# A change to a kernel

A Trainium2 kernel in raw Bass. Each change is traced through the code before it is run; then its result is given, and at the end why.

## The inputs

From the reference program:

~~~python
D_MODEL = 1024
BATCH = 1
SEQ = 256
DEPTH = 2
D_FF = 2816
EPS = 1e-6
NSA_HEADS = 8
NSA_KV_GROUPS = 2
HEAD_DIM = 64
NSA_WIDTH = NSA_HEADS * HEAD_DIM
KV_WIDTH = NSA_KV_GROUPS * HEAD_DIM
CMP_BLOCK = 32
CMP_STRIDE = 16
CMP_HIDDEN = 128
SLC_BLOCK = 64
RATIO = SLC_BLOCK // CMP_STRIDE
SLC_TOP_N = 16
WINDOW = 512
Q_BLOCK = 128
FORCE_BONUS = 1e4
CONV_WIDTH = 512
CONV_K = 3
IN_SIZES = (NSA_WIDTH, 3 * NSA_HEADS, KV_WIDTH, KV_WIDTH, KV_WIDTH, KV_WIDTH,
            KV_WIDTH, KV_WIDTH, CONV_WIDTH, CONV_WIDTH, CONV_WIDTH)
IN_COLS = sum(IN_SIZES)
IN_SPLITS = tuple(int(s) for s in np.cumsum(IN_SIZES)[:-1])
MIX_OUT = NSA_WIDTH + CONV_WIDTH
RWKV_HEAD = 64
RWKV_HEADS = D_MODEL // RWKV_HEAD
DECAY_LORA = 64
AAA_LORA = 64
GATE_LORA = 128
LNX_EPS = 64e-5
DEPTH_2 = 1
MEM_LEN = 256
SSD_HEADS = 16
SSD_HEAD_DIM = 64
SSD_INNER = SSD_HEADS * SSD_HEAD_DIM
SSD_GROUPS = 4
SSD_STATE = 128
SSD_CONV = 4
SSD_CHUNK = 128
ATT_HEADS = 16
ATT_HEAD_DIM = 64
KV_RANK = 256
def setup_inputs(seed=0):
    out = dict(first_inputs(seed))
    for name, value in second_inputs(seed + 1).items():
        if name != "x":
            out[name + "_2"] = value
    for name, value in third_inputs(seed + 2).items():
        if name != "x":
            out[name + "_3"] = value
    return out
def setup_inputs(seed=0):
    import zlib
    import numpy as np
    out = dict(_drawn_inputs(seed))
    spreads = {}
    factors = {'gla_b_gate_3': 3.42, 'gla_norm_3': 35.028, 'kv_norm_3': 23.006, 'swa_sinks_3': 64.0}
    for name, (base, spread) in spreads.items():
        noise = np.random.default_rng([zlib.crc32(name.encode()), seed]).standard_normal(out[name].shape)
        drawn = base * np.exp(spread * noise) if base else spread * noise
        out[name] = __import__('jax').numpy.asarray(drawn.astype(out[name].dtype))
    for name, factor in factors.items():
        out[name] = (out[name] * factor).astype(out[name].dtype)
    return out
~~~

## The kernel

This version passes the check below. Parts that the changes do not touch are left out, as marked.

~~~python
import itertools
from contextlib import ExitStack
import numpy as np
import concourse.bass as bass
from concourse import mybir
P = 128
D = 1024
FF = 2816
NF = FF // P
T1 = 256
T3 = 272
NPAR = 2
# ... lines 13 to 17 left out
ALPHA = 2.0 ** 0.25
# ... lines 19 to 25 left out
    at, out = 0, {}
# ... lines 27 to 46 left out
        at, n = CSTS[name]
# ... lines 48 to 79 left out
    at = np.concatenate([np.arange(16, T3), np.arange(16)]).astype(np.float32)
    ang = at[None, :] * freq[:, None].astype(np.float32)
    cos, sin, turn = np.ones((P, T3), np.float32), np.zeros((P, T3), np.float32), np.zeros((P, P), np.float32)
# ... lines 83 to 107 left out
class Line:
    def __init__(self, e, own):
        self.e, self.own, self.n, self.top = e, own, 0, {}
    def wait_ge(self, h, v):
        if self.top.get(id(h), 0) < v:
            self.top[id(h)] = v
            self.e.wait_ge(h, v)
    def mark(self, inst):
        inst.then_inc(self.own, 1)
        self.n += 1
    def turn(self):
        self.wait_ge(self.own, self.n)
    def tt(self, o, a, b, op):
        return self.e.tensor_tensor(o, a, b, op)
    def ts(self, o, a, s1, s2, op0, op1=None):
        if s2 is None:
            return self.e.tensor_scalar(o, a, s1, None, op0)
        return self.e.tensor_scalar(o, a, s1, s2, op0, op1)
    def stt(self, o, a, s, b, op0, op1):
        return self.e.scalar_tensor_tensor(o, a, s, b, op0, op1)
# ... lines 128 to 131 left out
    def act(self, o, a, f, **kw):
        return self.e.activation(o, a, f, **kw)
    def mm(self, o, a, b, first=True, final=True, loose=False):
        return self.e.matmul(o, a, b, start=first, stop=final, skip_group_check=loose)
    def mm3(self, o, a, b, first=True, final=True, loose=False):
# ... lines 137 to 143 left out
class Weights:
    def __init__(self, K):
        self.K, self.units = K, []
        self.raw, at = K.place("raw", NRAW * UNIT)
# ... lines 148 to 150 left out
        self.cvh, self.cvl, self.cvp, self.done = [K.sem(n) for n in ("cvh", "cvl", "cvp", "wdone")]
        self.at_act = self.at_dve = self.at_pool = self.nring = 0
        self.his, self.before, self.last = [], [], {}
    def add(self, *aps, spare=None, at=()):
        first, at = len(self.units), list(at)
        for i, ap in enumerate(aps):
            w, key = first + i, self.nring % NHI
            if i in at:
                key = id(spare), at.index(i) % len(spare)
                self.his.append(spare[key[1]])
            else:
                self.his.append(self.hi_[:, key * UNIT:(key + 1) * UNIT])
                self.nring += 1
            self.before.append(self.last.get(key))
            self.last[key] = w
            self.units.append(ap)
        return first
# ... lines 168 to 170 left out
    def col(self, w, k):
        return [x[:, k * P:(k + 1) * P] for x in self.views(w)]
# ... lines 173 to 178 left out
    def hi(self, act, upto):
        for w in range(self.at_act, min(upto, len(self.units))):
            act.wait_ge(self.landed[w % NRAW], 16 * (w // NRAW + 1))
            if self.before[w] is not None:
                act.wait_ge(*self.used(self.before[w]))
            r = w % NRAW * UNIT
            act.act(self.views(w)[0], self.raw[:, r:r + UNIT], ACT.Copy).then_inc(self.cvh, 1)
            self.at_act = w + 1
# ... lines 187 to 189 left out
        hi, lo = self.views(w)
        return e.tt(lo, self.raw[:, r:r + UNIT], hi.bitcast(F32), ALU.subtract)
    def lo(self, dve, upto):
        for w in range(self.at_dve, min(upto, len(self.units))):
            if w % 3 != 2:
                self.low(dve, w).then_inc(self.cvl, 1)
            self.at_dve = w + 1
    def lo_pool(self, pool, upto):
        for w in range(self.at_pool, min(upto, len(self.units))):
            if w % 3 == 2:
                self.low(pool, w).then_inc(self.cvp, 1)
            self.at_pool = w + 1
# ... lines 202 to 208 left out
class K:
    def __init__(self, nc, ctx, d, out):
# ... lines 211 to 213 left out
        self.at = (nc.sbuf_base + 63) // 64 * 64
        self.W = Weights(self)
# ... lines 216 to 218 left out
        self.xT = p3(self.place("xT", 8 * T3)[0][:, :], 8)
        h, at = self.place("hT_hi", 8 * T3)
        self.Hf, self.H = p3(h[:, :], 8), p3(self.alias("hh", at, 8 * T3)[:, :], 8)
        l, at = self.place("hT_lo", 8 * T3)
        self.Lf, self.L = p3(l[:, :], 8), p3(self.alias("hl", at, 8 * T3)[:, :], 8)
        self.HL = (self.H, self.L)
        self.yT = p3(self.place("yT", 8 * T3)[0][:, :], 8)
        self.sq_, at = self.place("sq", 8 * T3)
        self.sq, self.sqR = p3(self.sq_[:, :], 8), p3(self.alias("sqr", at, 8 * T3)[:, :], 8)
        self.rstd = p3(self.place("rstd", 3 * T3)[0][:, :], 3)
        self.tmp = p3(self.place("tmp", 4 * T3)[0][:, :], 4)
        self.small, _ = self.place("small", 464)
        self.NA = (nc.sbuf_usable_end - self.at) // 4 // 16 * 16
        self.A, self.Aat = self.place("arena", self.NA)
        self.banks = ctx.enter_context(nc.psum_tensor("ps", [P, 8, 512], F32))
        self.ps = [self.banks[:, i, :] for i in range(8)]
        self.ident, self.ones = self.c("ident"), self.c("ones")
    def place(self, name, n, dt=F32):
        at = self.at
        self.at += (4 * n + 63) // 64 * 64
        return self.nc.alloc_sbuf_tensor_at(name, [P, n], dt, offset=at), at
    def alias(self, name, at, n, dt=F32R):
# ... lines 241 to 258 left out
    def sig(self, name, n):
        b = self.count.get(name, 0)
        self.count[name] = b + n
        return Sig(self.sem(name), b, n)
# ... lines 263 to 269 left out
    def c(self, name, j=None, w=128):
        at, n = CSTS[name]
        if j is None:
            return self.cst[:, at:at + n]
        return self.cst[:, at + j * w:at + (j + 1) * w]
    def col(self, name, j):
        at = COLS[name][0] + j
        return self.cols[:, at:at + 1]
    def row(self, name):
        at, n = ROWS[name]
# ... lines 280 to 282 left out
class Enter:
    def __init__(self, K):
        self.K = K
# ... lines 286 to 289 left out
        K, W = self.K, self.K.W
# ... lines 291 to 306 left out
    def tables(self, pool):
        K, late = self.K, self.asked
# ... lines 309 to 312 left out
        pool.e.dma_start(K.rows[:, :], K.d["rows"].broadcast_to([P, NROW])).then_inc(self.c2, 16)
    def have(self, e):
        e.wait_ge(self.c2, 32)
    def x(self, k):
        return self.xl[k // 2], 16
    def upd_act(self, act, k):
        pass
# ... lines 320 to 323 left out
class Store:
    def __init__(self, K, prev):
        self.K, self.prev, self.ol = K, prev, K.sem("out")
    def pe(self, pe):
        pass
    def act(self, act):
        for k in range(8):
            self.prev.upd_act(act, k)
# ... lines 332 to 336 left out
    def sp(self, sp):
        for k in range(8):
            sp.wait_ge(*self.prev.x(k))
            sp.e.dma_start(self.K.out[k], self.K.xT[:, k, 0:T1]).then_inc(self.ol, 16)
        sp.wait_ge(self.ol, 128)
class Norm:
    def __init__(self, K, T, mult, add, bank, sq=None):
        self.K, self.T, self.mult, self.add, self.bank = K, T, mult, add, bank
        self.sq = K.sq if sq is None else sq
        self.sum, self.var, self.rs, self.spr = [K.sig(n, 1) for n in ("nsum", "nvar", "nrs", "nspr")]
# ... lines 347 to 349 left out
    def sums(self, pe, parts, first=True, final=True):
        K, ps = self.K, self.K.ps[self.bank]
        last = len(parts) - 1
        for i, (k, ready) in enumerate(parts):
            pe.wait_ge(*ready)
            for m, c, n in tiles(self.T):
                t = pe.mm(ps[0:n, m:m + 1], self.sq[:, k, c:c + n], K.ones[:, 0:1], first and i == 0 and m == 0,
                          final and i == last, True)
        if final:
            t.then_inc(self.sum.h, 1)
    def variance(self, dve, over=None, then=None):
        ps = self.K.ps[self.bank]
        dve.wait_ge(*self.sum(0))
        for n, a, b in self.parts:
            r, p = self.r[0:n, a:b], ps[0:n, a:b]
            if over is None:
                t = dve.ts(r, p, self.mult, self.add, ALU.mult, ALU.add)
            else:
                dve.turn()
                t = dve.stt(r, p, self.mult, over[0:n, a:b], ALU.mult, ALU.add)
        t.then_inc(self.var.h, 1)
        if then is not None:
            for n, a, b in self.parts:
                dve.mark(dve.ts(then[0][0:n, a:b], ps[0:n, a:b], self.mult * then[1], self.add * then[1], ALU.mult, ALU.add))
    def power(self, pool):
        half = self.K.c("half")
        pool.wait_ge(*self.var(0))
        for n, a, b in self.parts:
            t = pool.tt(self.r[0:n, a:b], self.r[0:n, a:b], half[0:n, :].broadcast_to([n, b - a]), ALU.pow)
        t.then_inc(self.rs.h, 1)
    def spread(self, pe):
        K = self.K
        pe.wait_ge(*self.rs(0))
        for m, c, n in tiles(self.T):
            t = pe.mm(self.out[:, c:c + n], self.r[0:n, m:m + 1].broadcast_to([n, P]), K.ident[0:n, 0:n])
        t.then_inc(self.spr.h, 1)
class RmsExit:
    BANK = 6
    def __init__(self, K, T, down, gain, j, half, over=None, sq=None):
        self.K, self.T, self.down, self.over = K, T, down, over
        self.sq = K.sq if sq is None else sq
        self.gain = lambda k: K.col(gain, j * 8 + k)
        f = 4.0 if half else 1.0
        self.norm = Norm(K, T, f / D, f * 1e-6, self.BANK, self.sq)
        self.y, self.ysq, self.pr, self.xu = [K.sig(*a) for a in (("y", 8), ("ysq", 8), ("pair", 3), ("xu", 8))]
        down.early = self.early
    def early(self, pe, n):
        if n == 6:
            pe.wait_ge(*self.y(0))
            self.norm.sums(pe, [(0, self.pr(0))], True, False)
        if n == 7:
            self.norm.sums(pe, [(2, self.pr(1))], False, False)
# ... lines 402 to 404 left out
    def act(self, act):
        K, T = self.K, self.T
        for n in range(8):
            act.wait_ge(*self.down.bank(n))
            act.act(self.sq[:, n, 0:T], self.down.ps(n)[:, 0:T], ACT.Square).then_inc(self.ysq.h, 1)
            if n in (1, 4):
                self.K.W.hi(act, self.down.upto(4 + n // 4))
    def dve(self, dve):
        K, T = self.K, self.T
        for n in range(8):
            if n == 6:
                self.norm.variance(dve, self.over)
            dve.wait_ge(*self.ysq(n))
            dve.cp(K.yT[:, n, 0:T], self.down.ps(n)[:, 0:T]).then_inc(self.y.h, 1)
            if n in (1, 3, 5):
                k = n - 1
                dve.tt(self.sq[:, k, 0:T], self.sq[:, k, 0:T], self.sq[:, k + 1, 0:T], ALU.add).then_inc(self.pr.h, 1)
            if n in (2, 4):
                self.K.W.lo(dve, self.down.upto(3 + n // 2))
    def pool(self, pool):
        self.K.W.lo_pool(pool, self.down.upto(5))
        self.norm.power(pool)
    def x(self, k):
        return self.xu(k)
    def upd_act(self, act, k):
        pass
    def upd_dve(self, dve, k):
        K, T = self.K, self.T
        dve.wait_ge(*self.norm.spr(0))
        x, y = K.xT[:, k, 0:T], K.yT[:, k, 0:T]
        dve.mark(dve.stt(y, y, self.gain(k), self.norm.out, ALU.mult, ALU.mult))
        dve.turn()
        dve.tt(x, x, y, ALU.add).then_inc(self.xu.h, 1)
    def upd_pool(self, pool):
        pass
# ... lines 440 to 503 stand in the diff
    def __init__(self, K, T, prev, gain, j, kept=True, led=False, bank=4):
        self.K, self.T, self.prev, self.led = K, T, prev, led
        self.lead = None
        self.gain = lambda k: K.col(gain, j * 8 + k)
        self.hh, self.hl, self.sq, self.pr = [K.sig(*a) for a in (("hh", 8), ("hl", 8), ("sq", 8), ("pair", 4))]
        if kept:
            self.rs = K.sig("rstd", 1)
        self.norm = Norm(K, T, 1.0 / D, 1e-6, bank)
        self.start = isinstance(prev, Enter)
        self.var, self.after = K.small[:, 0:3], 4e-6
    def act(self, act):
        K, T = self.K, self.T
        if self.start:
            act.wait_ge(*K.enter.gains())
            for k in range(8):
                self.high(act, k)
            K.W.hi(act, 4)
            K.enter.all(act)
            for k in range(8):
                self.square(act, k)
            return
        self.prev.upd_act(act, 0)
        for k in range(8):
            if k < 7:
                self.prev.upd_act(act, k + 1)
            self.high(act, k)
            self.square(act, k)
    def high(self, act, k):
        act.wait_ge(*self.prev.x(k))
        act.act(self.K.H[:, k, 0:self.T], self.K.xT[:, k, 0:self.T], ACT.Copy, scale=self.gain(k)).then_inc(self.hh.h, 1)
    def square(self, act, k):
        act.act(self.K.sq[:, k, 0:self.T], self.K.xT[:, k, 0:self.T], ACT.Square).then_inc(self.sq.h, 1)
    def dve(self, dve):
        K, T = self.K, self.T
# ... lines 538 to 540 left out
        for k in range(8):
# ... lines 542 to 544 left out
            dve.wait_ge(*self.hh(k))
# ... lines 546 to 551 left out
    def low(self, dve, k):
        K, T = self.K, self.T
        dve.stt(K.L[:, k, 0:T], K.xT[:, k, 0:T], self.gain(k), K.H[:, k, 0:T].bitcast(F32),
                ALU.mult, ALU.subtract).then_inc(self.hl.h, 1)
    def variance(self, dve):
        K, T = self.K, self.T
        for k in (0, 2, 4, 6):
            dve.wait_ge(*self.sq(k + 1))
            dve.tt(K.sq[:, k, 0:T], K.sq[:, k, 0:T], K.sq[:, k + 1, 0:T], ALU.add).then_inc(self.pr.h, 1)
        self.norm.variance(dve, then=(self.var, self.after))
    def pool(self, pool):
        self.prev.upd_pool(pool)
    def scale(self, act):
        act.wait_ge(*self.norm.spr(0))
        act.act(self.K.rstd[:, 2, 0:self.T], self.norm.out, ACT.Copy).then_inc(self.rs.h, 1)
    def root(self, pool):
        self.norm.power(pool)
class Again(Lazy):
    def __init__(self, K, T, lead, gain, j):
        self.K, self.T, self.prev, self.lead = K, T, lead, lead
        self.gain = lambda k: K.col(gain, j * 8 + k)
        self.hh, self.hl, self.rs = [K.sig(*a) for a in (("hh", 8), ("hl", 8), ("rstd", 1))]
        self.norm, self.start = lead.entry.norm, False
    def act(self, act):
        for k in range(8):
            act.wait_ge(*self.lead.done(k))
            self.high(act, k)
        self.lead.empty(act)
    def dve(self, dve):
        for k in range(8):
            dve.wait_ge(*self.hh(k))
            self.low(dve, k)
        self.lead.entry.variance(dve)
    def pool(self, pool):
        pass
    def root(self, pool):
        self.lead.turned(pool, self.rs)
class Split:
# ... lines 590 to 597 stand in the diff
                self.prev.upd_act(act, k + 1)
            act.wait_ge(*self.prev.x(k))
            act.act(K.H[:, k, 0:T], K.xT[:, k, 0:T], ACT.Copy).then_inc(self.hh.h, 1)
    def dve(self, dve):
        K, T = self.K, self.T
        self.prev.upd_dve(dve, 0)
# ... lines 604 to 613 stand in the diff
    def __init__(self, K, T, prev, gain, j=0, parts=True):
        self.K, self.T, self.prev, self.parts = K, T, prev, parts
        self.gain = lambda k: K.col(gain, j * 8 + k)
        self.sq, self.wh = K.sig("sq", 8), K.sig("whole", 8)
        if parts:
            self.hh, self.hl = K.sig("hh", 8), K.sig("hl", 8)
        self.norm = Norm(K, T, 1.0 / D, 1e-6, 4)
    def pe(self, pe):
        self.norm.sums(pe, [(k, self.sq(k)) for k in range(8)])
        self.norm.spread(pe)
    def act(self, act):
        K, T = self.K, self.T
        for k in range(8):
            self.prev.upd_act(act, k)
            act.wait_ge(*self.prev.x(k))
            act.act(K.sq[:, k, 0:T], K.xT[:, k, 0:T], ACT.Square).then_inc(self.sq.h, 1)
        for k in range(8 * self.parts):
            act.wait_ge(*self.wh(k))
            act.act(K.H[:, k, 0:T], K.sq[:, k, 0:T], ACT.Copy).then_inc(self.hh.h, 1)
    def dve(self, dve):
        K, T = self.K, self.T
# ... lines 635 to 637 left out
        dve.wait_ge(*self.norm.spr(0))
        for k in range(9):
# ... lines 640 to 643 left out
            if k and self.parts:
                dve.wait_ge(*self.hh(k - 1))
                dve.tt(K.L[:, k - 1, 0:T], K.sq[:, k - 1, 0:T], K.H[:, k - 1, 0:T].bitcast(F32),
                       ALU.subtract).then_inc(self.hl.h, 1)
# ... lines 648 to 650 left out
class Down:
    BANKS = (6, 7, 0, 1, 2, 3, 4, 5)
    def __init__(self, K, T, name, src, nk, ready, free=None, spare=()):
        self.K, self.T, self.src, self.nk, self.ready, self.free = K, T, src, nk, ready, free
        self.u = K.W.add(*[K.d[name][j] for j in range(nk)], spare=spare, at=range(nk - len(spare), nk))
        self.after = self.u + nk
# ... lines 657 to 659 left out
        self.early = None
    def upto(self, n):
        return min(self.after + n, self.reach)
    def ps(self, n):
        return self.K.ps[self.BANKS[n]]
    def bank(self, n):
        return self.fin(n) if n < 7 else self.K.W.used(self.u + self.nk - 1)
    def pe(self, pe):
        K, T, nk = self.K, self.T, self.nk
        ends = nk > 8
        groups = [range(3)] * ends + [(k,) for k in range(3 * ends, nk - 3)] + [range(nk - 3, nk)]
        for ks in groups:
            for n in range(8):
# ... lines 673 to 676 left out
                for k in ks:
                    K.W.need(pe, self.u + k)
                    pe.wait_ge(*self.ready(k))
                    w = [x[:, n * P:(n + 1) * P] for x in K.W.views(self.u + k)]
                    t = pe.mm3(self.ps(n)[:, 0:T], w, [x[:, k, 0:T] for x in self.src], k == 0, k == nk - 1)
                    if n == 7:
                        t.then_inc(K.W.done, 1)
                    elif k == nk - 1:
                        t.then_inc(self.fin.h, 1)
    def act(self, act):
        for k in range(self.nk - 3):
            self.K.W.hi(act, min(self.u + k + self.ahead, self.upto(3)))
# ... lines 689 to 694 left out
class Ffn:
    def __init__(self, K, T, wg, wu, wd, entry, exit_):
        self.K, self.T, self.entry = K, T, entry
# ... lines 698 to 703 left out
        self.down = Down(K, T, wd, K.hf, NF, self.hfl, lambda n: self.mul(NF - 4 + n // 2), K.spare)
        self.exit = exit_(self.down)
        self.next = len(K.W.units)
    def pair(self, j):
        i = j if j < 2 else (j + 1) % 4
        return self.K.ps[2 * i], self.K.ps[2 * i + 1]
    def unit(self, pe, u, ps):
        K, T = self.K, self.T
# ... lines 712 to 714 left out
        t.then_inc(K.W.done, 1)
    def pe(self, pe):
        K, T = self.K, self.T
        lead = self.lead
        start = lead or self.lazy and self.entry.start
        for i, k in itertools.product(range(4), range(8)) if start else [(i, k) for k in range(8) for i in range(4)]:
            pe.wait_ge(*self.entry.hl(k))
            K.W.need(pe, self.u + i)
            t = pe.mm3(K.ps[i][:, 0:T], K.W.col(self.u + i, k), [x[:, k, 0:T] for x in K.HL], k == 0, k == 7)
            if k == 7:
                t.then_inc(K.W.done, 1)
# ... lines 726 to 731 left out
        for j in range(2, NF):
# ... lines 733 to 736 left out
            if j == 2 and self.lazy:
                if lead:
                    pe.wait_ge(*self.entry.rs(0))
# ... lines 740 to 748 left out
    def act(self, act):
        K, T, W, u = self.K, self.T, self.K.W, self.u
        self.entry.act(act)
        W.hi(act, u + 8)
        if self.lazy:
            self.entry.scale(act)
        for j in range(NF):
            tmp = K.tmp[:, j % 4, 0:T]
            if j == 4 and self.lead:
                self.lead.kept(act)
            if self.lazy:
                act.wait_ge(*self.gsc(j))
                act.act(tmp, tmp, ACT.Silu).then_inc(self.sl.h, 1)
            else:
                act.wait_ge(*W.used(u + 2 * j))
                if j > 3:
                    act.wait_ge(*self.hfl(j - 4))
                act.act(tmp, self.pair(j)[0][:, 0:T], ACT.Silu).then_inc(self.sl.h, 1)
            W.hi(act, u + max(2 * j + 6, 8))
            act.wait_ge(*self.mul(j))
            act.act(K.hf[0][:, j, 0:T], tmp, ACT.Copy).then_inc(self.hfh.h, 1)
            W.hi(act, u + max(2 * j + 7, 9))
        self.down.act(act)
        self.exit.act(act)
        W.hi(act, self.next + 5)
    def dve(self, dve):
        K, T, W, u = self.K, self.T, self.K.W, self.u
        self.entry.dve(dve)
        W.lo(dve, u + 8)
        if self.lazy:
            dve.wait_ge(*self.entry.rs(0))
# ... lines 780 to 799 left out
        K, W, u = self.K, self.K.W, self.u
# ... lines 801 to 821 left out
class Param:
    def __init__(self, K, slot, *loads):
        self.K, self.slot, self.loads = K, slot, loads
        self.name = f"par{slot}"
        K.count[self.name] = K.count.get(self.name, 0) + 16 * len(loads)
        self.v = K.count[self.name]
    def view(self, i=0):
        off, w, p0, p1, _ = self.loads[i]
# ... lines 830 to 835 left out
class Mixer:
    def lin(self, pe, u, ps, src, T, ready=None):
        W = self.K.W
# ... lines 839 to 844 left out
    def first(self, pe, u, banks, src, T, ready):
        W = self.K.W
# ... lines 847 to 853 left out
class Nsa(Mixer):
    def __init__(self, K, entry, exit_):
        K.begin()
        self.K, self.entry = K, entry
# ... lines 858 to 871 left out
        self.S = buf(16 * T1, 8, 2, T1)
# ... lines 873 to 886 left out
        self.sc, self.mx, self.ex, self.pr, self.tr, self.pta, self.pv, self.oh, self.ol = [
            K.sig(n, 8) for n in ("scores", "rowmax", "exps", "probs", "turned", "pta", "pv", "oh", "ol")]
        self.down = Down(K, T1, "nsa_out", self.mix, 8, lambda k: self.ol(4 + k) if k < 4 else self.chl(k - 4), spare=spare)
# ... lines 890 to 893 left out
    def bank(self, j):
        return self.K.ps[j % 4]
    def pe(self, pe):
        K, W, ps, ev = self.K, self.K.W, self.K.ps, self.ev
# ... lines 898 to 946 left out
        K = self.K
# ... lines 948 to 956 left out
        K, m, u = self.K, w // 4, w % 4
# ... lines 958 to 972 left out
        K = self.K
# ... lines 974 to 992 left out
    def turn(self, pe, w):
        K, m, u = self.K, w // 4, w % 4
        pe.wait_ge(*self.pr(w))
        if w:
            pe.wait_ge(*self.pta(w - 1))
        else:
            pe.wait_ge(*self.fc(3))
        for r in range(2):
            h, b = 2 * u + r, K.ps[5 + r]
            for x in range(2):
                for c in range(m + 1):
                    at = (x * (m + 1) + c) * P
                    t = pe.tr(b[:, at:at + P], self.S[:, h, x, c * P:(c + 1) * P], K.ident)
        t.then_inc(self.tr.h, 1)
    def values(self, pe, w):
        K, m, u = self.K, w // 4, w % 4
# ... lines 1009 to 1024 left out
        K, W, ps, ev = self.K, self.K.W, self.K.ps, self.ev
# ... lines 1026 to 1096 left out
        K, W, ps, ev = self.K, self.K.W, self.K.ps, self.ev
# ... lines 1098 to 1143 left out
        K = self.K
# ... lines 1145 to 1152 left out
        K = self.K
# ... lines 1154 to 1162 left out
        K, z, t = self.K, self.z, self.K.tmp[:, c, 0:T1]
# ... lines 1164 to 1181 left out
        K = self.K
# ... lines 1183 to 1209 left out
        K, m, u = self.K, w // 4, w % 4
# ... lines 1211 to 1242 left out
        W = self.K.W
# ... lines 1244 to 1256 left out
class Rwkv(Mixer):
    C0 = float(np.exp(np.float64(-0.5)))
    EVERY, HOPS, NB, NS = 5, 23, 8, 5
    def __init__(self, K, entry, exit_):
        K.begin()
        self.K, self.entry = K, entry
# ... lines 1263 to 1272 left out
        W = 12288
# ... lines 1274 to 1278 left out
        hf, lf, y, sq, tmp = [flat(v) for v in (K.Hf, K.Lf, K.yT, K.sq, K.tmp)]
# ... lines 1280 to 1283 left out
        self.T = [s[:, 1536:2048].rearrange("p (i x c) -> p i x c", i=2, x=4) for s in slots]
# ... lines 1285 to 1295 left out
        self.var = [s[:, 96 + 8 * i:100 + 8 * i] for i in range(2)]
        sg = K.own
        self.xx, self.xt, self.hh, self.hl, self.xl = [
            sg(*a) for a in (("xx", 8), ("xmt", 24), ("xmh", 24), ("xml", 24), ("xlora", 3))]
# ... lines 1300 to 1316 left out
        self.down = Down(K, T1, "l1_w_o", K.HL, 8, lambda q: self.tl(q // 2), spare=spare)
# ... lines 1318 to 1346 left out
        K, W = self.K, self.K.W
# ... lines 1348 to 1365 left out
        K, ps = self.K, self.K.ps
# ... lines 1367 to 1400 left out
    def pe_hop(self, pe, i, s):
        K, ps = self.K, self.K.ps
        m, hg, cs = self.at(i)
        sl, ln = i % self.NS, i % 2
# ... lines 1405 to 1448 left out
        elif s < 14:
            lv, half = (s - 4) // 2, (s - 4) % 2
# ... lines 1451 to 1538 left out
    def upto(self, n):
        return self.u + 5 + (3 * n // 5 if n < 16 else n - 6 if n < 19 else 13 + (n - 19) // 2)
# ... lines 1541 to 1585 left out
    def act_hop(self, act, i, s):
        K, ps, C0 = self.K, self.K.ps, self.C0
        ln, sl = i % 2, i % self.NS
# ... lines 1589 to 1719 left out
    def dve_hop(self, dve, i, s):
        K, ps = self.K, self.K.ps
        m, hg, cs = self.at(i)
        ln, sl = i % 2, i % self.NS
# ... lines 1724 to 1756 left out
        elif s < 14:
            lv, half = (s - 4) // 2, (s - 4) % 2
# ... lines 1759 to 1786 left out
        elif s == 20:
            var = self.var[ln]
# ... lines 1789 to 1792 left out
        elif s == 21:
            y = self.reg(self.r, i).rearrange("p (h j) -> p h j", j=64)
            dve.wait_ge(*self.yw(i))
            dve.tt(y, y, bc(self.var[ln], 64), ALU.mult).then_inc(self.y1.h, 1)
        elif s == 22 and m:
            dve.wait_ge(*self.th(hg))
            dve.tt(K.L[:, 2 * hg:2 * hg + 2, 0:T1], self.Sb(i, 0)[:, :].rearrange("p (q t) -> p q t", q=2),
                   K.H[:, 2 * hg:2 * hg + 2, 0:T1].bitcast(F32), ALU.subtract).then_inc(self.tl.h, 1)
    def centre(self, dve, i):
# ... lines 1802 to 1811 left out
        t.then_inc(self.y0.h, 1)
# ... lines 1813 to 1834 left out
    def pool_hop(self, pool, i, s):
        K = self.K
        m, hg, cs = self.at(i)
        ln, sl = i % 2, i % self.NS
# ... lines 1839 to 1864 left out
        elif s == 20:
# ... lines 1866 to 1873 left out
            var = self.var[ln]
            pool.tt(var, var, K.c("half").broadcast_to([P, 4]), ALU.pow).then_inc(self.yw.h, 1)
# ... lines 1876 to 1884 left out
class Hybrid(Mixer):
    def __init__(self, K, entry, exit_):
# ... lines 1887 to 1945 left out
        self.s1, self.mx, self.ex, self.pr, self.tr, self.pta, self.pv, self.oh, self.ol = [
            K.sig(x, n) for x in ("scores", "rowmax", "exps", "probs", "turned", "pta", "pv", "oh", "ol")]
# ... lines 1948 to 1954 left out
    GATT = (5, 6, 7, 3, 4, 0, 1, 2)
    EARLY, LATE = 3, (0, 2, 4, 6, 8)
    def bank(self, j):
        return self.K.ps[j % 4 if j < 16 else j % 2]
    def gbank(self, x):
        return self.K.ps[6 if x == 1 else 7]
    def pe(self, pe):
        K, W, ps, ev = self.K, self.K.W, self.K.ps, self.ev
        self.first(pe, self.u, ps[0:4], K.HL, T1, self.entry.hl)
        tw, kw = [p3(self.pt.view(i), 8) for i in range(2)]
        pe.wait_ge(*self.pt.have())
        for m in range(2):
            for k in range(8):
                t = pe.mm(ps[6][:, 32 * m:32 * m + 32], K.xT[:, k, m * P:(m + 1) * P], tw[:, k, :], k == 0, k == 7)
        t.then_inc(self.tk.h, 1)
        for k in range(8):
            t = pe.mm(ps[7][0:64, 0:T1], kw[:, k, :], K.xT[:, k, 0:T1], k == 0, k == 7)
        t.then_inc(self.kx.h, 1)
        for j in range(4, 42):
            pe.wait_ge(*ev(j - (4 if j < 16 else 2)))
            self.lin(pe, self.u + j, self.bank(j), K.HL, T1)
            if j == 8:
# ... lines 1977 to 1997 left out
        pe.wait_ge(*self.yn(7))
# ... lines 1999 to 2070 left out
    def group(self, pe, n):
        m, gr = n // 4, n % 4
        tc = slice(m * P, (m + 1) * P)
        G, L, _ = self.gbanks(n)
# ... lines 2075 to 2176 left out
    def turn(self, pe, w):
        K, m, u = self.K, w // 8, w % 8
        pe.wait_ge(*self.pr(w))
        if w > 1:
            pe.wait_ge(*self.pta(w - 2))
        else:
            pe.wait_ge(*self.uve(w))
        for r in range(2):
            for c in range(m + 1):
                at = (r * (m + 1) + c) * P
                t = pe.tr(K.ps[4 + w % 2][:, at:at + P], self.S[:, w % 4, r, c * P:(c + 1) * P], K.ident)
        t.then_inc(self.tr.h, 1)
# ... lines 2189 to 2335 left out
    def dve(self, dve):
# ... lines 2337 to 2453 left out
        for k in range(9):
# ... lines 2455 to 2462 left out
            if k:
                dve.wait_ge(*self.ma(k - 1))
                dve.wait_ge(*self.mh(k - 1))
                dve.tt(self.mp[1][:, k - 1, :], self.merged[:, k - 1, :], self.mp[0][:, k - 1, :].bitcast(F32),
                       ALU.subtract).then_inc(self.ml.h, 1)
# ... lines 2468 to 2479 left out
    def decays(self, dve):
        dve.wait_ge(*self.t0(0))
        dve.wait_ge(*self.sp1(0))
        dve.stt(self.dt, self.dt, 0.0, self.scr, ALU.max, ALU.add).then_inc(self.sp2.h, 1)
# ... lines 2484 to 2488 left out
    def conv(self, dve, j):
# ... lines 2490 to 2498 left out
        dve.stt(v, u[:, 0:T1], wc[0], v, ALU.mult, ALU.add).then_inc(self.cv.h, 1)
    def decay(self, dve, n):
        K, m, gr = self.K, n // 4, n % 4
        G, L, _ = self.gbanks(n)
# ... lines 2503 to 2551 left out
    def rowmax(self, dve, w):
# ... lines 2553 to 2567 left out
        dve.ts(mx, mx, -1.0, None, ALU.mult).then_inc(self.mx.h, 1)
    def probs(self, dve, w):
# ... lines 2570 to 2577 left out
        t.then_inc(self.pr.h, 1)
    def pool(self, pool):
# ... lines 2580 to 2586 left out
        for j in range(42):
# ... lines 2588 to 2594 left out
            if j == 34:
                pool.wait_ge(*self.yv(0))
                pool.tt(self.nr, self.nr, K.c("half").broadcast_to([P, 8]), ALU.pow).then_inc(self.yw.h, 1)
# ... lines 2598 to 2608 left out
class Mem(Mixer):
    def __init__(self, K, entry, exit_):
# ... lines 2611 to 2618 left out
        self.mT = [K.over("mT" + "hl"[i], 13312 + 2048 * i, 8, T1) for i in range(2)]
# ... lines 2620 to 2623 left out
        self.st = [(K.small[:, 8 * w:8 * w + 1], K.small[:, 8 * w + 1:8 * w + 2]) for w in range(8)]
        self.mh, self.ml = K.sig("me_hi", 4), K.sig("me_lo", 4)
        self.ev = Evacs(K, "A" * 16)
        self.vf, self.ve, self.va = sg("me_v", 3), sg("me_vd", 2), sg("me_va", 2)
        self.sc, self.mx, self.ex, self.pr, self.tr, self.pta, self.pv, self.oh, self.ol = [
            K.sig(x, 8) for x in ("scores", "rowmax", "exps", "probs", "turned", "pta", "pv", "oh", "ol")]
        self.down = Down(K, T1, "w_mo", K.HL, 8, lambda k: self.ol(k // 2 * 2 + 1), spare=spare)
        self.exit = exit_(self.down)
        self.next = len(K.W.units)
    def bank(self, j):
        return self.K.ps[2 + j % 4 if j < 8 else j % 2]
# ... lines 2635 to 2651 stand in the diff
                self.scores(pe, j - 9)
                self.scores(pe, j - 8)
        for k in range(8):
            w = self.u + 16 + k
            W.need(pe, w)
            hi, lo = W.views(w)
            for m in range(2):
                for h in range(2):
                    t = pe.mm3(ps[4 + 2 * m + h][:, :], [x[:, k, m * P:(m + 1) * P] for x in self.mT],
# ... lines 2661 to 2663 left out
            t.then_inc(W.done, 1)
# ... lines 2665 to 2682 left out
    def turn(self, pe, w):
        pe.wait_ge(*self.pr(w))
        if w > 1:
            pe.wait_ge(*self.pta(w - 2))
        for c in range(2):
            t = pe.tr(self.K.ps[w % 2][:, c * P:(c + 1) * P], self.S[:, w, c * P:(c + 1) * P], self.K.ident)
        t.then_inc(self.tr.h, 1)
# ... lines 2690 to 2699 left out
    def act(self, act):
# ... lines 2701 to 2703 left out
        for j in range(17):
# ... lines 2705 to 2715 left out
            if j > 9 and j % 2 == 0:
                for w in (j - 10, j - 9):
                    mx, den = self.st[w]
                    act.wait_ge(*self.mx(w))
                    act.act(self.S[:, w, :], ps[2 + w % 2][:, 0:T1], ACT.Exp, bias=mx, accum_out=den).then_inc(self.ex.h, 1)
# ... lines 2721 to 2735 left out
    def dve(self, dve):
# ... lines 2737 to 2758 left out
        for w in range(8):
# ... lines 2760 to 2762 left out
            dve.tt(K.L[:, 2 * h:2 * h + 2, c], ps[w % 4][:, 0:T1].rearrange("p (i t) -> p i t", i=2),
                   K.H[:, 2 * h:2 * h + 2, c].bitcast(F32), ALU.subtract).then_inc(self.ol.h, 1)
# ... lines 2765 to 2772 left out
    def early_dve(self, dve):
        mem = p3(self.pm.view(), 8)
        dve.wait_ge(*self.pm.have())
        for q in range(0, 8, 2):
            dve.wait_ge(*self.mh(q // 2))
            dve.tt(self.mT[1][:, q:q + 2, :], mem[:, q:q + 2, :], self.mT[0][:, q:q + 2, :].bitcast(F32),
                   ALU.subtract).then_inc(self.ml.h, 1)
    def rowmax(self, dve, w):
# ... lines 2781 to 2784 left out
        dve.ts(mx, mx, -1.0, None, ALU.mult).then_inc(self.mx.h, 1)
    def probs(self, dve, w):
# ... lines 2787 to 2791 left out
        dve.ts(s, s, den, None, ALU.mult).then_inc(self.pr.h, 1)
# ... lines 2793 to 2805 left out
class Enter3:
# ... lines 2807 to 2818 left out
    def act(self, act):
        pass
# ... lines 2821 to 2827 left out
    def x(self, k):
        return self.prev.x(k)
    def upd_act(self, act, k):
        self.prev.upd_act(act, k)
        if k == 0:
            act.wait_ge(*self.mc(0))
# ... lines 2834 to 2840 left out
class Gla(Mixer):
# ... lines 2842 to 2964 left out
    def sums(self, pe, h):
        K = self.K
        pe.wait_ge(*self.oq(h))
        pe.wait_ge(*(self.ov(h - 1) if h else self.ac(3)))
        for i in range(2):
            for m, c, n in TILES:
                t = pe.mm(K.ps[2][0:n, 384 + m:385 + m], self.o2[:, i, c:c + n], K.ones[:, 0:1],
                          i == 0 and m == 0, i == 1, True)
        t.then_inc(self.osm.h, 1)
    def spread(self, pe, h):
        K = self.K
        pe.wait_ge(*self.orr(h))
        if h:
            pe.wait_ge(*self.osc(h - 1))
        for m, c, n in TILES:
            t = pe.mm(K.ps[3][:, c:c + n], self.r[h][0:n, m:m + 1].broadcast_to([n, P]), K.ident[0:n, 0:n])
        t.then_inc(self.osp.h, 1)
# ... lines 2982 to 3133 left out
    def variance(self, dve, h):
        dve.wait_ge(*self.osm(h))
        for n, a, b in ((P, 0, 2), (16, 2, 3)):
            t = dve.ts(self.r[h][0:n, a:b], self.K.ps[2][0:n, 384 + a:384 + b], 1.0 / 256, 1e-6, ALU.mult, ALU.add)
        t.then_inc(self.ov.h, 1)
# ... lines 3139 to 3151 left out
    def pool(self, pool):
# ... lines 3153 to 3157 left out
        for j in range(24):
            W.lo_pool(pool, self.u + j + 6)
            if j in self.SUM:
                h = self.SUM.index(j)
                r, half = self.r[h], K.c("half")
# ... lines 3163 to 3191 left out
class Shared(Mixer):
# ... lines 3193 to 3206 left out
    def done(self, k):
# ... lines 3208 to 3240 left out
    def act(self, act):
        self.entry.act(act)
# ... lines 3243 to 3285 left out
    def x(self, k):
        return self.entry.prev.x(k)
    def upd_act(self, act, k):
        pass
# ... lines 3290 to 3408 left out
    def turn(self, pe, w):
        b = self.K.ps[4]
        pe.wait_ge(*self.pr(w))
        if w:
            pe.wait_ge(*self.pta(w - 1))
        else:
            pe.wait_ge(*self.tb(0))
        for r in range(2):
            pe.tr(b[:, r * P:(r + 1) * P], self.row(w)[:, 176 * r:176 * r + P], self.K.ident)
        t = pe.tr(b[0:48, 256:384], self.row(w)[:, P:176], self.K.ident)
        t.then_inc(self.tr.h, 1)
# ... lines 3420 to 3788 left out
~~~

## The check

Each version is built for the chip and then run in the instruction-level simulator with its race detector on. The run must end, and the outputs must be finite and agree with the reference within bounds. A version can fail by a data race, a semaphore race, a deadlock, NaN or inf, wrong values, a read of memory that it has not written, or a refusal by the build. The simulator fills memory that was never written with NaN and refuses most reads of bytes that still belong to an earlier tile.

## Change 1, to the kernel above

~~~diff
--- before.py
+++ after.py
@@ -440,64 +440,116 @@
 class LayerExit:
     def __init__(self, K, T, down, n, half):
         self.K, self.T, self.down, self.n = K, T, down, n
-        self.f = 2.0 if half else 1.0
-        self.norm = Norm(K, T, 1.0 / D, self.f * self.f * 1e-5, 6)
-        self.y, self.mn, self.yc, self.ysq, self.pr = [
-            K.sig(*a) for a in (("y", 8), ("mean", 1), ("yc", 8), ("ysq", 8), ("pair", 3))]
+        self.f = 1.0 / (ALPHA * (2.0 if half else 1.0))
+        self.y, self.mn, self.yc, self.ysq = [K.sig(*a) for a in (("y0", 1), ("mean", 1), ("yc", 8), ("ysq", 8))]
+        self.sum, self.off, self.var, self.rs, self.spo, self.spr = [
+            K.sig(s, 1) for s in ("lsum", "loff", "lvar", "lrs", "lspo", "lspr")]
         self.yn, self.xa = K.sig("yn", 8), K.sig("xa", 8)
-        self.mean = down.ps(2)
-    def means(self, pe):
-        K, T = self.K, self.T
-        pe.wait_ge(*self.y(2))
-        for k in range(8):
-            pe.wait_ge(*self.y(k))
-            t = pe.mm(self.mean[:, 0:T], K.ones, K.yT[:, k, 0:T], k == 0, k == 7)
-        t.then_inc(self.mn.h, 1)
-    def squares(self):
-        return [(2 * i, self.pr(i)) for i in range(3)] + [(k, self.ysq(k)) for k in (6, 7)]
+        self.r, self.nd, self.v, self.q = [K.small[:, at:at + 2] for at in (300, 304, 308, 312)]
+        self.first, self.sums, self.ob, self.rb = [down.ps(i) for i in (0, 1, 0, 2)]
+        down.early = self.early
+    def bias(self, k):
+        return self.K.col(f"ln{self.n}_b_2", k)
+    def early(self, pe, n):
+        if n == 2:
+            pe.wait_ge(*self.y(0))
+            pe.mm(self.first[:, 0:self.T], self.K.ones, self.K.yT[:, 0, 0:self.T]).then_inc(self.mn.h, 1)
+        if n == 4:
+            pe.wait_ge(*self.yc(1))
+            self.add(pe, 0)
+        if n > 3:
+            self.add(pe, n - 3)
+    def add(self, pe, k):
+        K = self.K
+        pe.wait_ge(*self.yc(k))
+        if k:
+            for m in range(2):
+                pe.mm(self.sums[:, 4 + m:5 + m], K.yT[:, k, m * P:(m + 1) * P], K.ones[:, 0:1], False, k == 7, True)
+        pe.wait_ge(*self.ysq(k))
+        for m in range(2):
+            t = pe.mm(self.sums[:, m:m + 1], K.sq[:, k, m * P:(m + 1) * P], K.ones[:, 0:1], k == 0 and m == 0, k == 7, True)
+        if k == 7:
+            t.then_inc(self.sum.h, 1)
+    def tail(self, pe):
+        for k in (5, 6, 7):
+            self.add(pe, k)
+    def spread(self, pe, of, ready, to, done):
+        pe.wait_ge(*ready(0))
+        for m in range(2):
+            t = pe.mm(to[:, m * P:(m + 1) * P], of[:, m:m + 1].broadcast_to([P, P]), self.K.ident)
+        t.then_inc(done.h, 1)
+    def offset(self, pe):
+        self.spread(pe, self.nd, self.off, self.ob, self.spo)
+    def root(self, pe):
+        self.spread(pe, self.r, self.rs, self.rb, self.spr)
     def pe(self, pe):
-        self.means(pe)
-        self.norm.sums(pe, self.squares())
-        self.norm.spread(pe)
+        self.tail(pe)
+        self.offset(pe)
+        self.root(pe)
     def act(self, act):
         K, T = self.K, self.T
-        K.W.hi(act, self.down.upto(5))
+        K.W.hi(act, self.down.upto(4))
         for k in range(8):
             act.wait_ge(*self.yc(k))
             act.act(K.sq[:, k, 0:T], K.yT[:, k, 0:T], ACT.Square).then_inc(self.ysq.h, 1)
+            if k == 3:
+                K.W.hi(act, self.down.upto(5))
     def dve(self, dve):
         K, T = self.K, self.T
-        for n in range(8):
-            dve.wait_ge(*self.down.bank(n))
-            dve.stt(K.yT[:, n, 0:T], K.xT[:, n, 0:T], ALPHA * self.f, self.down.ps(n)[:, 0:T],
-                    ALU.mult, ALU.add).then_inc(self.y.h, 1)
-            if n in (2, 4):
-                K.W.lo(dve, self.down.upto(3 + n // 2))
+        y = lambda k: K.yT[:, k, 0:T]
+        x = lambda k: K.xT[:, k, 0:T]
+        c = self.first[:, 0:T]
+        dve.wait_ge(*self.down.bank(0))
+        dve.stt(y(0), self.down.ps(0)[:, 0:T], self.f, x(0), ALU.mult, ALU.add).then_inc(self.y.h, 1)
+        K.W.lo(dve, self.down.upto(4))
         dve.wait_ge(*self.mn(0))
-        dve.wait_ge(*self.y(7))
-        for k in range(8):
-            y = K.yT[:, k, 0:T]
-            dve.stt(y, self.mean[:, 0:T], -1.0 / D, y, ALU.mult, ALU.add).then_inc(self.yc.h, 1)
-            if k in (3, 5, 7):
-                i = k - 3
-                dve.wait_ge(*self.ysq(i + 1))
-                dve.tt(K.sq[:, i, 0:T], K.sq[:, i, 0:T], K.sq[:, i + 1, 0:T], ALU.add).then_inc(self.pr.h, 1)
-        self.norm.variance(dve)
+        dve.wait_ge(*self.y(0))
+        dve.stt(y(0), c, -1.0 / P, y(0), ALU.mult, ALU.add).then_inc(self.yc.h, 1)
+        dve.mark(dve.stt(y(1), c, -1.0 / P, x(1), ALU.mult, ALU.add))
+        for k in range(1, 8):
+            if k < 7:
+                dve.mark(dve.stt(y(k + 1), c, -1.0 / P, x(k + 1), ALU.mult, ALU.add))
+            dve.wait_ge(*self.down.bank(k))
+            dve.turn()
+            dve.stt(y(k), self.down.ps(k)[:, 0:T], self.f, y(k), ALU.mult, ALU.add).then_inc(self.yc.h, 1)
+            if k == 4:
+                K.W.lo(dve, self.down.upto(5))
+        dve.wait_ge(*self.sum(0))
+        dve.ts(self.nd, self.sums[:, 4:6], -1.0 / D, None, ALU.mult).then_inc(self.off.h, 1)
+        dve.wait_ge(*self.off(0))
+        dve.mark(dve.tt(self.q, self.nd, self.nd, ALU.mult))
+        dve.turn()
+        dve.mark(dve.stt(self.v, self.sums[:, 0:2], 1.0 / D, self.q, ALU.mult, ALU.subtract))
+        dve.turn()
+        dve.ts(self.v, self.v, 0.0, 1e-5 / ALPHA ** 2, ALU.max, ALU.add).then_inc(self.var.h, 1)
+        dve.wait_ge(*self.spo(0))
+        dve.wait_ge(*self.yc(7))
+        for k in range(self.AHEAD):
+            self.centred(dve, k)
+    AHEAD = 3
+    def centred(self, dve, k):
+        y = self.K.yT[:, k, 0:self.T]
+        dve.wait_ge(*self.ysq(k))
+        dve.mark(dve.tt(y, y, self.ob[:, 0:self.T], ALU.add))
     def pool(self, pool):
-        self.K.W.lo_pool(pool, self.down.upto(5))
-        self.norm.power(pool)
+        K = self.K
+        K.W.lo_pool(pool, self.down.upto(5))
+        pool.wait_ge(*self.var(0))
+        pool.tt(self.r, self.v, K.c("half").broadcast_to([P, 2]), ALU.pow).then_inc(self.rs.h, 1)
     def x(self, k):
         return self.xa(k)
     def upd_act(self, act, k):
         K, T = self.K, self.T
         act.wait_ge(*self.yn(k))
-        act.act(K.xT[:, k, 0:T], K.yT[:, k, 0:T], ACT.Identity,
-                bias=K.col(f"ln{self.n}_b_2", k)).then_inc(self.xa.h, 1)
+        act.act(K.xT[:, k, 0:T], K.yT[:, k, 0:T], ACT.Identity, bias=self.bias(k)).then_inc(self.xa.h, 1)
     def upd_dve(self, dve, k):
         K, T = self.K, self.T
-        dve.wait_ge(*self.norm.spr(0))
+        dve.wait_ge(*self.spr(0))
         y = K.yT[:, k, 0:T]
-        dve.stt(y, y, K.col(f"ln{self.n}_g_2", k), self.norm.out, ALU.mult, ALU.mult).then_inc(self.yn.h, 1)
+        dve.turn()
+        dve.stt(y, y, K.col(f"ln{self.n}_g_2", k), self.rb[:, 0:T], ALU.mult, ALU.mult).then_inc(self.yn.h, 1)
+        if k + self.AHEAD < 8:
+            self.centred(dve, k + self.AHEAD)
     def upd_pool(self, pool):
         pass
 class Lazy:
@@ -590,8 +642,15 @@
     def __init__(self, K, T, prev):
         self.K, self.T, self.prev = K, T, prev
         self.hh, self.hl = K.sig("hh", 8), K.sig("hl", 8)
+        self.beside = isinstance(prev, LayerExit)
     def act(self, act):
         K, T = self.K, self.T
+        if self.beside:
+            for k in range(8):
+                act.wait_ge(*self.prev.yn(k))
+                act.act(K.H[:, k, 0:T], K.yT[:, k, 0:T], ACT.Identity, bias=self.prev.bias(k)).then_inc(self.hh.h, 1)
+                self.prev.upd_act(act, k)
+            return
         self.prev.upd_act(act, 0)
         for k in range(8):
             if k < 7:
@@ -604,10 +663,14 @@
         for k in range(8):
             if k < 7:
                 self.prev.upd_dve(dve, k + 1)
-            dve.wait_ge(*self.prev.x(k))
             dve.wait_ge(*self.hh(k))
-            dve.tt(K.L[:, k, 0:T], K.xT[:, k, 0:T], K.H[:, k, 0:T].bitcast(F32),
-                   ALU.subtract).then_inc(self.hl.h, 1)
+            if self.beside:
+                dve.stt(K.L[:, k, 0:T], K.yT[:, k, 0:T], self.prev.bias(k), K.H[:, k, 0:T].bitcast(F32),
+                        ALU.add, ALU.subtract).then_inc(self.hl.h, 1)
+            else:
+                dve.wait_ge(*self.prev.x(k))
+                dve.tt(K.L[:, k, 0:T], K.xT[:, k, 0:T], K.H[:, k, 0:T].bitcast(F32),
+                       ALU.subtract).then_inc(self.hl.h, 1)
     def pool(self, pool):
         self.prev.upd_pool(pool)
 class Full:
@@ -2635,17 +2698,16 @@
     def pe(self, pe):
         K, W, ps, ev = self.K, self.K.W, self.K.ps, self.ev
         prev = self.entry.prev
-        if self.early:
-            prev.means(pe)
         for j in range(16):
             if j > 3:
                 pe.wait_ge(*ev(j - 4 if j < 10 else j - 2))
             elif self.early:
-                pe.wait_ge(*prev.y(7))
+                pe.wait_ge(*prev.yc(7))
+            if j == 1 and self.early:
+                prev.tail(pe)
             if j == 2 and self.early:
-                prev.norm.sums(pe, prev.squares())
-            if j == 3 and self.early:
-                prev.norm.spread(pe)
+                prev.offset(pe)
+                prev.root(pe)
             self.lin(pe, self.u + j, self.bank(j), self.mT if j < 8 else K.HL, T1,
                      (lambda k: self.ml(k // 2)) if j < 8 else self.entry.hl)
             if j > 8 and j % 2:
~~~

### Trace

1. Hunks in order.
- `LayerExit.__init__`: `f` becomes `1/(ALPHA*...)`; new signals `y0` (1), `lsum, loff, lvar, lrs, lspo, lspr`; `pair` and `Norm` dropped; `r, nd, v, q` at `small[:, 300:314]`; `first, sums, ob, rb` = `down.ps(0,1,0,2)` = banks 6, 7, 6, 0; `down.early` is set.
- PE: `early`, `add`, `tail`, `spread`, `offset`, `root` replace `means` and `squares`.
- ACT: `W.hi` split into `upto(4)` and `upto(5)`.
- DVE: centring by the mean of chunk 0, offset `nd`, variance `v`, `centred`.
- Pool: pow from `v` into `r`. `upd_dve` reads `rb` and calls `centred`.
- `Split`: the `beside` path reads `yT` plus bias.
- `Mem.pe`: waits `yc(7)`, `tail` at j=1, `offset` and `root` at j=2.

2. Arithmetic. `y = x + f*down` is the old `ALPHA*f_old*x + down` divided by `ALPHA*f_old`; the old epsilon `f_old²*1e-5` becomes `1e-5/ALPHA**2`, as written. `c/128` is the mean of chunk 0, so centred chunk 0 sums to zero, and `if k:` rightly omits it from columns 4:6. `nd` is minus the remaining mean, `v = sumsq/D - nd²`, and `centred` adds `nd` before the scale. The formula matches.

3. Bank 7 flags. `add(0)` issues `start` at m=0 into column 0, which clears the bank's written bits. Columns 1, 4 and 5 are first written without `start`, so they overwrite, then accumulate for k up to 7. The Trainium skill, "PSUM — Partial Sum Buffer", names this idiom for disjoint columns. No later `start` reaches bank 7 before `sum`: Down's bank n=1 is finished, and `Mem.bank(0)`, `bank(1)` are ps[2], ps[3].

4. `early` by hand. The call site in `Down.pe` (lines 673 to 676) is left out; `RmsExit.early` shows it is called with n in the last group. n=2: wait `y(0)`, matmul into bank 6, `mn`. DVE's `y(0)` needs only `down.bank(0)`, already issued, and its read of bank 6 completes before the PE write. n=4: wait `yc(1)`, `add(0)`, `add(1)`; DVE's read of bank 7 is the instruction that raises `yc(1)`, so the overwrite is ordered. n=5, 6, 7: `add(2)`, `add(3)`, `add(4)`. `add(4)` needs `yc(4)`, which needs bank 4, issued earlier. `tail` needs `yc(7)`, which needs `W.used(u+nk-1)` from n=7. No cycle on these lines.

5. Weight conversions in the chain. `W.lo(dve, upto(4))` stands before `yc(0)`; ACT runs `W.hi(upto(4))` before its wait on `yc(0)`. `W.lo(dve, upto(5))` follows `yc(4)`; ACT's `W.hi(upto(5))` follows square 3, which needs `yc(3)`, issued earlier. Could `hi` wait on `used(before[w])` of a unit that n=7 releases? If so, ACT would stall before `ysq(0)` while PE waits in `add(0)`. `Down` places its last units in `spare`, and `RmsExit.act` already converts `upto(4)` at n=1 and `upto(5)` at n=4 ahead of squares that its `early` needs at n=6. For the mixers the size of `spare` and `reach` are left out.

6. Signal counts. `yc`: one increment for k=0 plus seven; `ysq` 8; `y0, mean, lsum, loff, lvar, lrs, lspo, lspr` one each on both paths (`pe`, or `Mem.pe`). `pair` is dropped in both allocation and increments, so shared bases stay consistent. `Mem.dve` and `Mem.act` are partly left out.

7. DVE same-engine order. `y(0)` is reread after `wait y(0)`. At k=1: marks for y(1), y(2), then `turn`, then the update of y(1). At k=7: no mark, `turn` covers y(7) marked at k=6. `nd` is read after `wait off(0)`; `q` and `v` are each followed by `turn`. `centred(k)` rewrites y(k) after `ysq(k)` and after `spo(0)`, which follows PE's reads of `yT` through `lsum`, `loff`. `upd_dve` turns before the scale. Each instruction has at most one PSUM tensor input.

8. Bank 6 rewrite. `offset` overwrites `c`. The last read of `c` is the mark for y(7) at k=6, completed before `turn`, then `yc(6)`, `sum`, `off`. Ordered. Bank 0 (`rb`): DVE's read of `down.ps(2)` raises `yc(2)`, before `root`.

9. Late readers of bank 6. `centred(k+3)` now reads bank 6 inside `upd_dve(k)`, the last one, `centred(7)`, in `upd_dve(4)`. Does the next phase write bank 6 or bank 0 before that?
- In `Split.dve` the order is `upd(0)`, then per k `upd(k+1)` and `hl(k)`. `upd(4)` is issued at k=3, before `hl(3)`, and `upd(5)` turns on its mark before `hl(4)`.
- `Hybrid.pe` writes ps[6] after `first`, which consumes `hl(0..7)`, so bank 6 is free. ps[0] as `rb` replaces nothing harder than before only if the first write waits. `Ffn.pe` at (i=0, k=0) waits `hl(0)` and starts into ps[0], while `upd_dve(2..7)` still read `rb`.
- In the old code `norm.out` came from `Norm(..., 6)`; its definition (lines 347 to 349) is left out, but the bank argument is 6, and `RmsExit` uses `BANK = 6`. The new `rb` is `down.ps(2)` = `BANKS[2]` = bank 0.

10. Following bank 0. After `Mem`'s `LayerExit`, or any `LayerExit` followed by an `Ffn` or `Hybrid` with a `Split` entry, PE's first matmul targets `K.ps[0]` after only `hl(0)`. On DVE, `hl(0)` is issued after `upd(0)` and `upd(1)`; `upd(2)` comes next and reads `self.rb[:, 0:T]`, bank 0. PE writes `K.ps[0][:, 0:T]` on `hl(0)`, and nothing orders that write against the reads in `upd(2..7)`. In `Ffn.pe` the order for a non-lazy entry is `[(i, k) for k in range(8) for i in range(4)]`, so (0,0) is first. `Hybrid.first` uses `ps[0:4]` with `entry.hl`; its body is left out. The added `beside` flag shows that `Split` follows `LayerExit`, and the non-lazy branch of `Ffn.act` fits a `Split` entry. The same bytes are both written and read, so the values would also be corrupted.

11. The `Mem` path. j=0..3 use ps[2..5] after `yc(7)`; j=8 uses ps[0] after `ev(4)` and `entry.hl`, whose use inside `lin` is left out. If it waits per k, this is the same overlap with `rb`, unless `ev(4)` already puts PE behind those reads.

12. `xT` readiness. `hl` no longer implies `xa(k)`. `Hybrid.pe` reads `K.xT` by matmul after `first` and `pt.have()`. `hl(7)` follows `hh(7)`, and the write of `xT[:, 7]` is issued after it on ACT with only `xa` raised. PE has no printed wait on `xa(7)`, so that read is unordered whenever `Hybrid`'s entry is a `Split` beside a `LayerExit`. Earlier chunks are written ahead of `hh(7)` in ACT queue order, so `hl(7)` covers them.

13. Weighing. No build refusal, deadlock or count error appears in the printed lines, and the arithmetic holds. The strongest fault is the PE write into bank 0 after `hl(0)` against DVE's later reads of `rb`; second is the unguarded `xT` read in `Hybrid.pe`. Both depend on the phase wiring, which is left out, but both are unordered accesses. The forecast is a data race.

Verdict before the run: it fails with a data race (chance of passing: 10 in 100).

### Result

The version failed with a data race.

~~~text
PsumBankConflict: PSUM bank conflict (core 0): PE WRITE(ps) and the earlier DVE READ(ps) both use PSUM bank 0, partitions 0-31, and nothing orders them: the earlier instruction is DVE instruction #1357 and engine PE is only synchronized with DVE instructions through #1356.
Prior Instruction I-10004 : DVE TensorScalarPtr wait:S[s_own_dve]>=182 out=[dt.float32@yT_61_set+544:[[2176, 128], [1, 256]]] in=[dt.float32@yT_61_set+544:[[2176, 128], [1, 256]], dt.float32@cols_54_set+194:[[592, 128], [1, 1]], dt.float32@ps_set:[[4096, 128], [1, 256]]] op0=AluOpType.mult reverse0=False op1=AluOpType.mult reverse1=False apply_transpose=False is_tensor_scalar_addr=False is_scalar_tensor_tensor=True is_tensor_tensor_scan=False negate_second_output=False  update:S[s_yn]++1
Current Instruction I-26932 :  PE Matmult wait:S[s_cvp]>=131 out=[dt.float32@ps_set:[[4096, 128], [1, 256]]] in=[dt.float32r@hh_58_set:[[2176, 128], [1, 256]], dt.float32r@hi_51_set+1024:[[5120, 128], [1, 128]]] start_tensor_calc=True stop_tensor_calc=False tile_size=(128, 128) tile_position=(0, 0) 
~~~

## Trying a fix

Step 10 found it: DVE #1357 scales `yT` chunk 2 (+544 = 2*272) from `rb` in bank 0; the PE write there takes chunk 0 of `hh`. PE stops at #1356. `rb` needs a bank idle until `hl(7)`; bank 7, `down.ps(1)`, is spent after `v`.

~~~diff
--- before.py
+++ after.py
@@ -447,5 +447,5 @@
         self.yn, self.xa = K.sig("yn", 8), K.sig("xa", 8)
         self.r, self.nd, self.v, self.q = [K.small[:, at:at + 2] for at in (300, 304, 308, 312)]
-        self.first, self.sums, self.ob, self.rb = [down.ps(i) for i in (0, 1, 0, 2)]
+        self.first, self.sums, self.ob, self.rb = [down.ps(i) for i in (0, 1, 0, 1)]
         down.early = self.early
     def bias(self, k):
~~~

DVE's last read of `sums` precedes `var`, Pool's `rs` and then `root`, so rewriting bank 7 is ordered. `Ffn` reaches bank 7 at j=2 and `Mem` at its later value products, both after every `hl`, hence after every `upd_dve`. No count or space changes. The remaining risks are left-out banks in `Gla`, should it follow such an exit, and a fault hidden behind this one, such as step 12's `xT` read. Chance of passing: 77 in 100.

The patched version failed with a data race.

~~~text
RaceCondition: Single-core race (core 0)
READ(xT_56) without proper synchronization with prior op WRITE(xT_56) which is Activation instruction #1025, but this READ is only synchronized with Activation instructions through #1024.
Prior Instruction I-4180 : ACT Activation out=[dt.float32@xT_56_set+1904:[[2176, 128], [1, 256]]] in=[dt.float32@yT_61_set+1904:[[2176, 128], [1, 256]], dt.float32@cols_54_set+207:[[592, 128], [1, 1]], 1, 0] func=ActivationFunctionType.Identity  update:S[s_xa]++1
Current Instruction I-27046 :  PE Matmult out=[dt.float32@ps_set+3072:[[4096, 128], [1, 32]]] in=[dt.float32@par_52_set+224:[[4096, 128], [1, 32]], dt.float32@xT_56_set+1904:[[2176, 128], [1, 128]]] start_tensor_calc=False stop_tensor_calc=True tile_size=(128, 128) tile_position=(0, 0) 
~~~

### A second try, on top of the first

The bank 0 fault is gone; one it hid shows, the one step 12 named. PE reads `xT_56` at +1904 = 7*272, chunk 7, into `ps` +3072, bank 6: the `tw` matmul of `Hybrid.pe`. ACT #1025 writes that chunk, with `s_xa`; PE knows ACT through #1024. In the `beside` path `hh(7)` precedes `upd_act(7)` on ACT, and `hl(7)` needs only `hh(7)`. Dropping `prev.x(k)` from that path set this off, since `hl` then no longer covers `xT`. PE needs its own wait. `x(7)` counts all eight increments, from `xa` here or `xu` after an `RmsExit`, so one wait also covers the `kw` products. Putting the wait back in `Split.dve` would undo the change's aim. The printed `Lazy` and `Store` readers wait on `prev.x`.

~~~diff
--- before.py
+++ after.py
@@ -2026,4 +2026,5 @@
         self.first(pe, self.u, ps[0:4], K.HL, T1, self.entry.hl)
         tw, kw = [p3(self.pt.view(i), 8) for i in range(2)]
+        pe.wait_ge(*self.entry.prev.x(7))
         pe.wait_ge(*self.pt.have())
         for m in range(2):
~~~

After this wait PE is ordered behind ACT's write of chunk 7 and, by queue order, the earlier chunks. ACT issues `upd_act(7)` straight after `hh(7)`, needing only `yn(7)`, so no cycle arises. No increment is added. Later `xa` increments come from the same engine. The remaining risks are a left-out reader of `xT` that also leaned on `hl`, and `Hybrid`'s entry, whose left-out construction likely gives it `prev` as `Split` does. Chance of passing: 80 in 100.

The patched version passed the check.

The runs confirm both faults: moving `rb` alone cleared bank 0, and with the wait added the check passed; the patched version was not run on a chip. Both hunks cure, though the wait alone was not tried and holds even the first `tw` product until chunk 7 is written. The first try asked for a bank idle until `hl(7)`; `hl(6)` is enough, since `upd_dve(7)`, the last reader of `rb`, is issued before it. The forecasts guessed at left-out lines for `Gla` and `Hybrid`'s entry; the pass bears out the latter.

## Why change 1 failed

The Trainium skill, "PSUM — Partial Sum Buffer", gives the first rule: two engines on one bank and quadrant at once raise an error, and such reads mostly return wrong data. A read of `rb` that came after the matmul's write would get the matmul's values, so a chip can be harmed too. Before the change the scale likely sat in bank 7, outside `ps[0:4]`.

The second rule: a semaphore raised by a compute instruction covers only its engine's compute up to that increment and what that engine had waited for by then. The waits on `prev.x(k)` in `Split.act`, ahead of `hh`, and in `Split.dve` had carried `xT` into `hl`; the `beside` path has neither.

The trace in hindsight. The trace's forecast was right, by the right cause: step 10 decided it, and step 12's second fault showed once the first was gone. One clause of step 5 is false: the `early` of `RmsExit` at n=6 needs `pr(0)`, so squares 0 and 1, which `RmsExit.act` issues before both conversions; only squares 2 and 3, needed at n=7, stand behind `upto(4)`, and none that `early` needs stands behind `upto(5)`. The first message does not name its phase; the second run's race in `Hybrid.pe`, little more than a hundred instruction names later, makes `first` there likely. The patched version leaves the lines of steps 3 to 8 as they were apart from `rb`, so the stall feared in step 5 did not occur in the simulator. Steps 4, 5, 6, 9, 10, 11 and 12 rested on left-out lines; step 11 stays open.

To carry over. When a change moves a PSUM result that the next phase's entry still reads chunk by chunk, compare its bank with the banks of that phase's first matmuls; where they share one, check that the wait before the write covers the last read and not only chunk 0. When a change drops a wait from a chain, look for later readers that leaned on it through that chain.
